# A change to a kernel

A Trainium2 kernel in raw Bass. Each change is traced through the code before it is run; then its result is given, and at the end why.

## The inputs

From the reference program:

~~~python
D_MODEL = 1024
BATCH = 1
SEQ = 512
DEPTH = 2
BRANCH_WIDTH = 512
N_BRANCHES = 3
SWA_Q_HEADS = 8
SWA_KV_HEADS = 2
SWA_GROUP = SWA_Q_HEADS // SWA_KV_HEADS
SWA_HEAD_DIM = BRANCH_WIDTH // SWA_Q_HEADS
WINDOW = 128
N_BUCKETS = 32
MAX_DISTANCE = 128
CONV_CHANNELS = BRANCH_WIDTH
CONV_WIDTH = 31
MLA_HEADS = 8
MLA_Q_RANK = 256
MLA_KV_RANK = 128
MLA_NOPE_DIM = 64
MLA_ROPE_DIM = 32
MLA_V_DIM = BRANCH_WIDTH // MLA_HEADS
ROPE_THETA = 10000.0
Q_BLOCK = 128
D_FF = 4 * D_MODEL
EPS = 1e-6
NEG_INF = -1e30
IN_SPLIT_SIZES = (
    SWA_Q_HEADS * SWA_HEAD_DIM,
    SWA_KV_HEADS * SWA_HEAD_DIM,
    SWA_KV_HEADS * SWA_HEAD_DIM,
    2 * CONV_CHANNELS,
    MLA_Q_RANK,
    MLA_KV_RANK,
    MLA_ROPE_DIM,
    N_BRANCHES * D_MODEL,
)
IN_COLS = sum(IN_SPLIT_SIZES)
IN_SPLIT_POINTS = tuple(sum(IN_SPLIT_SIZES[: i + 1]) for i in range(len(IN_SPLIT_SIZES) - 1))
GRID_W = 64
CTX_LEN = 256
F32 = jnp.float32
A_HEADS = 4
A_QK_DIM = 64
A_V_DIM = 2 * A_QK_DIM
def setup_inputs(seed=0):
    out = dict(first_inputs(seed))
    for name, value in second_inputs(seed + 1).items():
        if name != "x":
            out[name + "_2"] = value
    return out
def setup_inputs(seed=0):
    import zlib
    import numpy as np
    out = dict(_drawn_inputs(seed))
    spreads = {}
    factors = {'swa_sinks': 8.0,
     'g_q_norm': 8.0,
     'g_kv_norm': 5.289,
     'b_dw': 2.92,
     'b_conv_ln': 5.789,
     'l0_norm1_2': 4.492,
     'l0_lam_q1_2': 5.845,
     'l0_lam_k1_2': 3.059,
     'l0_lam_q2_2': 8.0,
     'l0_lam_k2_2': 8.0,
     'l0_subln_2': 5.529,
     'l0_w2_f_2': 8.0,
     'l0_w2_b_2': 8.0,
     'l0_a0_2': 8.0,
     'l0_lnx_w_2': 8.0,
     'l0_lnx_b_2': 30.43,
     'l1_norm1_2': 2.926,
     'l1_norm2_2': 3.063,
     'l1_conv_b_2': 28.349,
     'l1_a_log_f_2': 3.648,
     'l1_d_skip_2': 64.0,
     'l1_ssm_norm_2': 25.604,
     'l1_gk_b_f_2': 8.0,
     'l1_gk_b_b_2': 8.0,
     'l1_gla_norm_2': 8.0,
     'l0_norm2_2': 4.138}
    for name, (base, spread) in spreads.items():
        noise = np.random.default_rng([zlib.crc32(name.encode()), seed]).standard_normal(out[name].shape)
        drawn = base * np.exp(spread * noise) if base else spread * noise
        out[name] = __import__('jax').numpy.asarray(drawn.astype(out[name].dtype))
    for name, factor in factors.items():
        out[name] = (out[name] * factor).astype(out[name].dtype)
    return out
~~~

## The kernel

This version passes the check below. Parts that the changes do not touch are left out, as marked.

~~~python
import math
from contextlib import ExitStack
import numpy as np
import concourse.bass as bass
from concourse import mybir
F32 = mybir.dt.float32
F32R = mybir.dt.float32r
I32 = mybir.dt.int32
ALU = mybir.AluOpType
ACT = mybir.ActivationFunctionType
AX = mybir.AxisListType.X
P = 128
BANK = 512
D_MODEL, SEQ, CTX, DEPTH, D_FF = 1024, 512, 256, 2, 4096
# ... lines 15 to 18 left out
def _const_table():
    parts, at, col = [], {}, 0
# ... lines 21 to 26 left out
        at[name] = (col, a.shape[1])
# ... lines 28 to 38 left out
        for to in (64, 96):
# ... lines 40 to 55 left out
    row, to = i[:, None] % 64, np.arange(64)[None, :]
# ... lines 57 to 60 left out
    for l in range(6):
        b = 1 << l
        pair = row // (2 * b) == to // (2 * b)
        lower, upper = pair & (row // b > to // b), pair & (row // b < to // b)
# ... lines 65 to 87 left out
        self.cleared = None
# ... lines 89 to 99 left out
        self.block = self.cm.__enter__()
        closing = self.closing
        @self.block.gpsimd
        def _(pool):
            for _, handle in closing:
                pool.sem_clear(handle)
# ... lines 106 to 108 left out
        for cm, _ in self.closing:
# ... lines 110 to 129 left out
        at = -(-self.nc.sbuf_base // 32) * 32
# ... lines 131 to 137 left out
        at, width = CONST_AT[name]
# ... lines 139 to 152 left out
class Split:
# ... lines 154 to 180 left out
    def load(self, sp, pair, source):
        sp.dma_start(self.raw[:, pair % 2], source).then_inc(self.landed[pair % 2], 16)
# ... lines 183 to 219 left out
def gemm(kit, name, weights, n_cols, rhs, tokens, evacuate, engine="scalar", following=None, settle=None, **places):
# ... lines 221 to 229 left out
    with Split(kit, name, tokens, **places) as split:
        summed = ph.sem(f"{name}_summed")
        emptied = ph.sem(f"{name}_emptied")
        with ph as block:
            @block.sync
            def _(sp):
                if split.fetch is None:
                    split.load(sp, 0, weights[:, :, 0:256])
                    split.load(sp, 1, weights[:, :, 256:512])
                def turn(i, pairs):
                    for s in range(pairs):
                        sp.wait_ge(split.w_ready, i * 4 + (2 * s - 2))
                        split.load(sp, s, weights[:, :, bass.ds(i * 512 + s * 256, 256)])
                full = n // 4
                if full > 1:
                    with sp.Fori(1, full) as i:
# ... lines 246 to 251 left out
            def _(pe):
# ... lines 253 to 261 left out
                if full > 1:
                    with pe.Fori(1, full) as i:
# ... lines 264 to 269 left out
            def _(act):
# ... lines 271 to 280 left out
                with act.Fori(0, turns) as i:
# ... lines 282 to 284 left out
            def _(dve):
# ... lines 286 to 297 left out
                with dve.Fori(0, turns) as i:
# ... lines 299 to 317 left out
            def _(sp):
                early(sp)
        if store is not None:
            @block.sync
            def _(sp):
                for j in range(tiles):
                    sp.wait_ge(scaled, j + 1)
                    sp.dma_start(store[:, j, :], out[:, j, :]).then_inc(ended, 16)
                sp.wait_ge(ended, 16 * tiles)
        @block.scalar
        def _(act):
            for j in range(tiles):
                act.activation(squares[:, j, 0:tokens], x[:, j, 0:tokens], ACT.Square).then_inc(squared, 1)
            act.activation(kit.stat[:, 63:64], kit.const("ones")[:, 0:1], ACT.Sqrt)
            act.wait_ge(stepped, 1)
            act.activation(stat, stat, ACT.Sqrt).then_inc(rooted, 1)
            if shift:
                for n, (t0, w) in enumerate(spans):
                    for j in range(tiles):
                        act.wait_ge(scaled, n * tiles + j + 1)
                        act.activation(out[:, j, t0:t0 + w], out[:, j, t0:t0 + w], ACT.Identity,
                                       bias=shift(j, n)).then_inc(ended, 1)
# ... lines 340 to 393 left out
def attention(kit, name, units, p_buf, pt_buf, small, beside=()):
# ... lines 395 to 416 left out
    with ph as block:
# ... lines 418 to 453 left out
        def _(dve):
# ... lines 455 to 473 left out
            for u in range(n + 2):
                works = beside[u * len(beside) // n:(u + 1) * len(beside) // n]
# ... lines 476 to 513 left out
            def _(sp):
                early(sp)
        @block.tensor
        def _(pe):
            for b in range(blocks):
                if b >= 8:
                    pe.wait_ge(taken, b - 7)
                for c in range(4):
                    mm = pe.transpose(ps[:, b % 8, c * P:(c + 1) * P], y_tok[:, b, c * P:(c + 1) * P],
                                      kit.const("ident"))
                mm.then_inc(turned, 1)
        @block.vector
        def _(dve):
            for b in range(blocks):
                dve.wait_ge(turned, b + 1)
                src, dst = ps[:, b % 8, :].rearrange("p (c n) -> p c n", c=4), out[:, 0:4, b * P:(b + 1) * P]
                if place:
                    for c in range(4):
                        op = place(dve, c, src[:, c, :], dst[:, c, :], b)
                elif gain is not None:
                    op = dve.tensor_scalar(dst, src, gain, None, ALU.mult)
                else:
                    op = dve.tensor_copy(dst, src)
                op.then_inc(taken, 1)
# ... lines 538 to 547 left out
def opening(kit, d, x2, pack_sb, cols, cvec, cos_sin, bias_dram):
# ... lines 549 to 554 left out
    with ExitStack() as ctx:
# ... lines 556 to 573 left out
        with ph as block:
# ... lines 575 to 596 left out
            def _(pool):
                pool.memset(masked[:, :], MASKED).then_inc(blank, 1)
                pool.memset(cvec[:, :, :], 0.0).then_inc(zeroed, 1)
# ... lines 600 to 616 left out
            def _(pe):
                pe.wait_ge(cut, 2)
                for c in range(chunks):
                    if c % 8 == 0:
                        pe.wait_ge(compared, c // 8 + 1)
                    if c >= 8:
                        pe.wait_ge(taken, c - 7)
                    x = reached[:, c // 8 % 2, c % 8 * BANK:(c % 8 + 1) * BANK]
                    pe.matmul(ps[:, c % 8, :], spread_hi[:, :], x, start=True, stop=False)
                    pe.matmul(ps[:, c % 8, :], spread_lo[:, :], x, start=False, stop=True).then_inc(made, 1)
            @block.vector
            def _(dve):
# ... lines 629 to 659 left out
                freq, quarter, lead = (kit.const("mla_freq", rows)[:, n:n + 1] for n in range(3))
# ... lines 661 to 663 left out
                chain(dve.tensor_scalar(turns[rows, :], angle[rows, :], 1.0 / (2 * math.pi), quarter,
# ... lines 665 to 673 left out
class Gates:
# ... lines 675 to 688 left out
    def load(self, sp, n):
        if n >= GATE_TILES:
            return
        at = AT_CKV + n * P if n < 2 else AT_GATES + (n - 2) * P
        if n >= 2:
            sp.wait_ge(self.ready, n - 1)
        sp.dma_start(self.raw[:, n % 2], self.w_in[:, :, at:at + P]).then_inc(self.landed[n % 2], 16)
# ... lines 696 to 702 left out
    def first(self, sp):
        self.load(sp, 0)
        self.load(sp, 1)
# ... lines 706 to 750 left out
    def sp(self, sp, halves):
        for n in self.finished(halves):
            self.load(sp, n + 4)
# ... lines 754 to 772 left out
def grouped_attention(kit, name, groups, gates, plan, taps, taps_per_group, y, opening=None, beside=None,
# ... lines 774 to 784 left out
        at = u % 2 * 24 + 4 * k
# ... lines 786 to 789 left out
    with ph as block:
# ... lines 791 to 793 left out
        def _(sp):
            for u in range(n + 1):
                gates.sp(sp, plan[u][0])
                gates.sp(sp, plan[u][1])
                if beside:
                    beside.sync(sp, u, adjusted)
            if closing:
                closing(sp)
        @block.tensor
        def _(pe):
            for u in range(n + 1):
# ... lines 805 to 821 left out
                if beside:
                    beside.tensor(pe, u)
# ... lines 824 to 832 left out
                if u >= 1 and u - 1 in lasts:
                    b = lasts.index(u - 1)
# ... lines 835 to 842 left out
        def _(act):
            for u in range(n + 1):
# ... lines 845 to 857 left out
                if beside:
                    beside.scalar(act, u)
# ... lines 860 to 869 left out
                if u >= 1 and u - 1 in lasts:
                    b = lasts.index(u - 1)
# ... lines 872 to 876 left out
        def _(dve):
            chain = Chain(dve, stepped)
            for u in range(n + 1):
# ... lines 880 to 908 left out
                if beside:
                    beside.vector(dve, u)
# ... lines 911 to 947 left out
def window_attention(kit, proj, pack, gates, taps, plan, load_bias, biased, bias, side, u, kpe, cos_sin, y):
# ... lines 949 to 954 left out
    beside = WindowBeside(kit, gates, load_bias, kpe, cos_sin, latent_keys, gated)
    def opening(block):
        @block.sync
        def _(sp):
            gates.load(sp, 2)
            gates.load(sp, 3)
            gates.sp(sp, (0, 1))
        @block.gpsimd
        def _(pool):
            for kb in keys:
                pool.memset(kb[:, 0:P], 0.0)
            pool.memset(values[:, 0, :], 0.0)
            pool.memset(kpe, 0.0)
            pool.memset(u[:, :, 0:TAPS - 1], 0.0).then_inc(padded, 1)
            pool.wait_ge(padded, 1)
            pool.wait_ge(beside.placed, 1)
            for hd in range(1, MLA_HEADS):
                pool.tensor_copy(latent_keys[64:P, hd, :], latent_keys[64:P, 0, :])
        @block.tensor
        def _(pe):
            for b in range(BLOCKS):
                mm = pe.transpose(ps[:, 7, b * P:(b + 1) * P], proj[:, N_V, b * P:(b + 1) * P], kit.const("ident"))
            mm.then_inc(turned, 1)
            gates.multiply(pe, (0, 1))
            pe.wait_ge(padded, 1)
            pe.wait_ge(swapped, 1)
            pe.wait_ge(valued, 2)
        @block.scalar
        def _(act):
            gates.round(act, 0)
            act.activation(keys[1][0:64, P:], proj[64:128, N_K, :], ACT.Copy)
            act.activation(keys[1][64:128, P:], proj[0:64, N_K, :], ACT.Copy).then_inc(swapped, 1)
            gates.round(act, 1)
            for c in range(4):
                act.activation(proj[:, N_U + 4 + c, :], proj[:, N_U + 4 + c, :], ACT.Sigmoid).then_inc(bent, 1)
            gates.act(act, (0, 1))
            act.wait_ge(padded, 1)
# ... lines 992 to 1029 left out
    grouped_attention(kit, "window", groups, gates, plan, taps, 8, y, opening, beside)
# ... lines 1031 to 1041 left out
            def _(sp):
                following(sp)
            @block.scalar
            def _(act):
                for c in range(4):
                    act.wait_ge(centred, c + 1)
                    act.activation(sq[:, c, :], y[:, c, :], ACT.Square).then_inc(squared, 1)
                act.activation(kit.stat[:, 63:64], kit.const("ones")[:, 0:1], ACT.Sqrt)
                act.wait_ge(stepped, 1)
                act.activation(stat, stat, ACT.Sqrt).then_inc(rooted, 1)
                act.activation(kit.stat[:, 62:63], kit.const("ones")[:, 0:1], ACT.Sigmoid)
                for c in range(4):
                    act.wait_ge(normed, c + 1)
                    act.activation(sq[:, c, :], y[:, c, :], ACT.Sigmoid, bias=pack("b_ln", c)).then_inc(bent, 1)
# ... lines 1056 to 1122 left out
        def _(pool):
            pool.wait_ge(q_landed, 96)
            turned = w_q.rearrange("p k h n -> p (k h) n")[:, :, 96:112]
            pool.tensor_scalar(turned, turned, -1.0, None, ALU.mult).then_inc(negated, 1)
# ... lines 1127 to 1245 left out
class MergeLoads:
# ... lines 1247 to 1254 left out
    def weights(self, sp, pair):
        s, t = pair // 4, pair % 4
        sp.dma_start(self.raw[:, pair % 2], self.w_branch[:, 4 * s:4 * s + 4, t * 256:(t + 1) * 256])\
            .then_inc(self.landed[pair % 2], 16)
# ... lines 1259 to 1279 left out
        def _(sp):
            sp.wait_ge(w_ready, 2)
            loads.weights(sp, 2)
            for n in range(3, MERGE_UNITS):
                sp.wait_ge(bent, n - 2)
                loads.logit(sp, n)
                if n % 2 == 0 and n // 2 + 1 < MERGE_UNITS // 2:
                    sp.wait_ge(w_ready, n)
                    loads.weights(sp, n // 2 + 1)
            following(sp)
# ... lines 1290 to 1366 left out
def first_block(kit, x, d, bias_dram, logits, cos_sin, pack2_sb, cvec, mods):
    nc, ph = kit.nc, kit.ph
    with ExitStack() as ctx:
# ... lines 1370 to 1380 left out
        with nc.Fori(0, DEPTH) as layer:
# ... lines 1382 to 1384 left out
                def _(sp):
                    sp.dma_start(pack_sb[:, :], d["pack1"][bass.ds(layer, 1)].rearrange("a p n -> (a p) n"))\
                        .then_inc(loaded, 16)
                    sp.wait_ge(loaded, 16)
# ... lines 1389 to 1406 left out
                    staged = mb("gates_staged", [P, 3, SEQ], F32, attending)
                    side = mb("window_side", [P, 1920], F32, attending)
                    bias = mb("window_bias", [P, 2, SWA_HEADS, 2 * P], F32, attending)
                    flat = proj[:, :, :].rearrange("p k n -> p (k n)")
                    gates = Gates(kit, w_in, (h_hi, h_lo), staged, logits, ys[2][:, 3, :], ys[2][:, 2, :])
                    taps = Taps(kit, pack, u, ys[1])
                    biased, bias_held = zip(*(ph.held_sem(f"bias_landed{s}") for s in range(2)))
                    def load_bias(sp, b):
                        sp.dma_start(bias[:, b % 2, :, :], bias_dram[b].rearrange("h q k -> q h k"))\
                            .then_inc(biased[b % 2], 16)
                    def following(sp):
                        gates.first(sp)
                        load_bias(sp, 0)
                        load_bias(sp, 1)
                    gemm(kit, "project", w_in, 2048, h, SEQ,
                         lambda act, j, banks: act.activation(flat[:, bass.ds(j * SEQ, SEQ)], banks[0], ACT.Copy),
                         fetch=fetch, in_place=h_hi, low_place=h_lo, following=following)
                    ph.live.extend(bias_held)
                    window_attention(kit, proj, pack, gates, taps, window_plan, load_bias, biased, bias, side, u,
                                     ys[2][:, 2, :], cos_sin, ys[0])
                    queries = bias[:, :, :, :].rearrange("p a h n -> p (a h n)").rearrange("p (h n) -> p h n", n=SEQ)
                    latent_prepare(kit, proj, pack, gates, taps, w_q_up, w_kv_up, cos_sin, ys[2], queries)
                    ph.live.append(taps.held)
                    latent_attention(kit, proj, gates, taps, latent_plan, queries, ys[2])
                with ExitStack() as merging:
                    merged = mb("merged", [P, KD, SEQ], F32, merging)
                    with ExitStack() as weighing:
                        slots = mb("gate_logits", [P, 3, SEQ], F32, weighing)
                        bent = mb("gate", [P, 3, SEQ], F32, weighing)
                        product = mb("gated", [P, 2, SEQ], F32, weighing)
                        ys_lo = [mb(f"merge_y_lo{n}", [P, 4, SEQ], F32R, weighing) for n in range(3)]
                        loads = MergeLoads(kit, gates, w_branch, logits)
                        loads.place(slots)
                        fetch = first_weights(kit, "mix_out", w_out)
                        ph.live.extend(gates.held)
                        conv_finish(kit, pack, ys[1], loads)
                        ph.live.extend(loads.held)
                        merge_branches(kit, ys, ys_hi, ys_lo, loads, merged, bent, product, fetch)
                    def add_to_x(dve, j, banks):
                        at = x[:, bass.ds(j, 1), :].rearrange("p a n -> p (a n)")
                        return dve.tensor_tensor(at, at, banks[0], ALU.add)
                    gemm(kit, "mix_out", w_out, D_MODEL, merged[:, :, :], SEQ, add_to_x, engine="vector", fetch=fetch)
            fetch = first_weights(kit, "mlp", w_up)
            norm(kit, "mlp_norm", x, KD, SEQ, lambda j, n: pack("g_mlp", j), h, early=fetch)
            with ExitStack() as modulating:
                at = PACK2_AT["mod_b0"]
                biases = pack2_sb[:, at:at + 96].rearrange("p (a n) -> p a n", a=2)[:, bass.ds(layer, 1), :]
                own = mods[:, bass.ds(layer, 1), :, :].rearrange("p a n e -> p (a n) e")
                modulation = Modulation(kit, modulating, layer_rows(d["mod_w"], layer),
                                        biases.rearrange("p a n -> p (a n)"), cvec, own)
                mlp(kit, "mlp", w_up, w_down, h, SEQ, add_to_x, fetch=fetch, beside=modulation)
                modulation.finish()
            with ph:
                pass
def mlp(kit, name, w_up, w_down, h, tokens, add_to_x, in_place=None, fetch=None, beside=None):
    nc, ph, ps = kit.nc, kit.ph, kit.ps
    quarters, up, tiles = D_FF // 1024, 8, 16
    spans = spans_of(tokens)
    room = 4
    def banks(t):
        b = t % room * len(spans)
        return [ps[:, b + s, 0:w] for s, (_, w) in enumerate(spans)]
    with Split(kit, name, tokens, in_place, fetch=fetch) as split, ExitStack() as ctx:
        def sb(suffix, shape, dtype):
            return ctx.enter_context(nc.sbuf_tensor(f"{name}_{suffix}", shape, dtype))
        hidden_hi, hidden_lo = (sb(n, [P, up, tokens], F32R) for n in ("hidden_hi", "hidden_lo"))
        relu, squares = sb("relu", [P, 2, tokens], F32), sb("squares", [P, tokens], F32)
        summed, relued, squared, rounded, ready, added = (ph.sem(f"{name}_{s}") for s in (
            "summed", "relued", "squared", "hidden_rounded", "hidden_ready", "added"))
        with ph as block:
            @block.sync
            def _(sp):
                def load(q, pair):
                    if pair < 4:
                        split.load(sp, pair, w_up[:, :, bass.ds(q * 1024 + pair * 256, 256)])
                    else:
                        split.load(sp, pair, w_down[:, bass.ds(q * KD, KD), (pair - 4) * 256:(pair - 3) * 256])
                def quarter(q, first):
                    for pair in range(8):
                        if not first or pair >= 2:
# ... lines 1487 to 1494 stand in the diff
                        quarter(q, False)
# ... lines 1496 to 1501 stand in the diff
                    for t in range(tiles):
                        if 4 <= t < 12:
                            pe.wait_ge(relued, q * up + (t - 3))
                        elif t >= 12:
                            pe.wait_ge(added, q * up + (t - 11))
                        elif not first:
                            pe.wait_ge(added, q * up + (t - 3))
                        arriving = None
                        if t == 0 and first:
                            arriving = lambda k: pe.wait_ge(split.x_ready, k + 1)
                        if t == up:
                            arriving = lambda k: pe.wait_ge(ready, q * up + (k + 1))
                        x = (split.x_hi, split.x_lo) if t < up else (hidden_hi, hidden_lo)
                        split.multiply(pe, q, t, x, banks(t), spans, tiles, arriving).then_inc(summed, 1)
                        if beside and t in (5, 10, 15):
                            beside.multiply(pe, q, t // 5 - 1)
                quarter(0, True)
                if beside:
                    for q in range(1, quarters):
                        quarter(q, False)
                else:
                    with pe.Fori(1, quarters) as q:
                        quarter(q, False)
            @block.scalar
            def _(act):
                split.round_weights(act, 0, 0, tiles)
                split.round_x(act, h)
                split.round_weights(act, 0, 1, tiles)
                def quarter(q, first, last):
                    for t in range(tiles):
                        act.wait_ge(summed, q * tiles + (t + 1))
                        if not last or t < tiles - 2:
                            split.round_weights(act, q, t + 2, tiles)
                        if t < up:
                            if not first or t >= 2:
                                act.wait_ge(squared, q * up + (t - 1))
                            for (t0, w), bank in zip(spans, banks(t)):
                                ins = act.activation(relu[:, t % 2, t0:t0 + w], bank, ACT.Relu)
                            ins.then_inc(relued, 1)
                            act.wait_ge(relued, q * up + (t + 1))
                            act.activation(hidden_hi[:, t, :], relu[:, t % 2, :], ACT.Square).then_inc(rounded, 1)
                quarter(0, True, False)
                with act.Fori(1, quarters - 1) as q:
                    quarter(q, False, False)
                quarter(quarters - 1, False, True)
            @block.vector
            def _(dve):
                split.rest_of_weights(dve, 0, 0, tiles)
                split.rest_of_x(dve, h)
                split.rest_of_weights(dve, 0, 1, tiles)
                def quarter(q, first, last):
                    for t in range(tiles):
                        if not last or t < tiles - 2:
                            split.rest_of_weights(dve, q, t + 2, tiles)
                        if t < up:
                            if not first or t >= 1:
                                dve.wait_ge(ready, q * up + t)
                            dve.wait_ge(relued, q * up + (t + 1))
                            dve.tensor_tensor(squares[:, :], relu[:, t % 2, :], relu[:, t % 2, :], ALU.mult)\
                                .then_inc(squared, 1)
                            dve.wait_ge(squared, q * up + (t + 1))
                            dve.wait_ge(rounded, q * up + (t + 1))
                            dve.tensor_tensor(hidden_lo[:, t, :], squares[:, :], hidden_hi[:, t, :].bitcast(F32),
                                              ALU.subtract).then_inc(ready, 1)
                        else:
                            if not first:
                                dve.wait_ge(added, q * up + (t - up + 1 - up))
                            dve.wait_ge(summed, q * tiles + (t + 1))
                            add_to_x(dve, t - up, banks(t)).then_inc(added, 1)
                quarter(0, True, False)
                with dve.Fori(1, quarters - 1) as q:
                    quarter(q, False, False)
                quarter(quarters - 1, False, True)
W = CTX + 1 + SEQ
WS = CTX + 2 + SEQ
T2 = CTX + SEQ
EVEN_A, EVEN_B = 1536, 1792
RW_R, RW_K, RW_V, RW_WA, RW_G = 0, 4, 8, 12, 13
DECAY = -math.exp(-0.5)
LAM_INIT = 0.8 - 0.6 * math.exp(0.0)
GN_EPS = 64e-5
PACK2 = [("mod_b0", 48), ("mod_b1", 48), ("n1_0", 8), ("n2_0", 8), ("n1_1", 8), ("n2_1", 8), ("final", 8),
         ("g_final", 8), ("c", 16), ("lam", 4), ("subln", 1), ("mu", 14), ("w0_f", 4), ("w0_b", 4), ("a0", 4),
         ("k_k", 4), ("k_a", 4), ("r_k", 4), ("lnx_w", 4), ("lnx_b", 4), ("conv_w", 40), ("conv_b", 8),
         ("dt_bias", 16), ("a_log", 16), ("d_skip", 4), ("ssm_norm", 4), ("gk_b", 4), ("gla_norm", 1)]
PACK2_AT = {n: sum(w for _, w in PACK2[:i]) for i, (n, _) in enumerate(PACK2)}
PACK2_WIDTH = sum(w for _, w in PACK2)
class Steps:
    def __init__(self, done, *names):
        self.done, self.names, self.i = done, names, None
    def value(self, turn, name):
        return turn * len(self.names) + (self.names.index(name) + 2)
    def before(self, turn):
        return turn * len(self.names) + 1
def over(column_block, n):
    return column_block.unsqueeze(1).broadcast_to([P, n, column_block.shape[-1]])
def along(columns, n):
    return columns.unsqueeze(2).broadcast_to([columns.shape[0], columns.shape[1], n])
class Modulation:
    def __init__(self, kit, ctx, weights, biases, cvec, mods):
        self.kit, self.weights, self.biases, self.cvec, self.mods = kit, weights, biases, cvec, mods
        self.chunks = ctx.enter_context(kit.nc.sbuf_tensor("mod_chunks", [P, 2, 2, 2048], F32))
        self.landed, held = zip(*(kit.ph.held_sem(f"mod_landed{s}") for s in range(2)))
        self.used, more = kit.ph.held_sem("mod_used")
        self.held = held + (more,)
    def load(self, sp, q, i):
        n = 3 * q + i
        if n >= 2:
            sp.wait_ge(self.used, n - 1)
        sp.dma_start(self.chunks[:, n % 2], self.weights[:, 2 * q:2 * q + 2, i * 2048:(i + 1) * 2048])\
            .then_inc(self.landed[n % 2], 16)
    def multiply(self, pe, q, i):
        n = 3 * q + i
        pe.wait_ge(self.landed[n % 2], 16 * (n // 2 + 1))
        for k in range(2):
            for j in range(4):
                mm = pe.matmul(self.kit.ps[32 * j:32 * j + 32, 4 + i, :], self.cvec[:, 2 * q + k, :],
                               self.chunks[:, n % 2, k, j * 512:(j + 1) * 512],
                               start=(q == 0 and k == 0), stop=(q == 3 and k == 1))
        mm.then_inc(self.used, 1)
    def finish(self):
        kit, ph, ps = self.kit, self.kit.ph, self.kit.ps
        ph.live.extend(self.held)
        rows = self.chunks[:, 0].rearrange("p k n -> p (k n)")[:, 0:1536].rearrange("p (i n) -> p i n", i=3)
        taken, turned = ph.sem("mod_taken"), ph.sem("mod_turned")
        with ph as block:
            @block.scalar
            def _(act):
                for i in range(3):
                    act.activation(rows[:, i, :], ps[:, 4 + i, :], ACT.Copy).then_inc(taken, 1)
            @block.tensor
            def _(pe):
                for i in range(3):
                    pe.wait_ge(taken, i + 1)
                    for b in range(4):
                        mm = pe.transpose(ps[:, i, b * P:(b + 1) * P], rows[:, i, b * P:(b + 1) * P], kit.const("ident"))
                    mm.then_inc(turned, 1)
            @block.vector
            def _(dve):
                for i in range(3):
                    dve.wait_ge(turned, i + 1)
                    for n in range(2):
                        src = ps[:, i, :].rearrange("p (b j e) -> p j b e", b=4, j=4)[:, :, :, n]
                        out = self.mods[:, 16 * i:16 * i + 16, n].rearrange("p (j b) -> p j b", j=4)
                        bias = self.biases[:, 16 * i:16 * i + 16].rearrange("p (j b) -> p j b", j=4)
                        dve.tensor_tensor(out, src, bias, ALU.add)
# ... lines 1648 to 1652 left out
        def _(dve):
            for m, (g, at) in enumerate(((g1, 8), (g2, 32))):
                dve.tensor_scalar(gains[:, m, :, :], mods[:, at:at + 8, :], 1.0, None, ALU.add).then_inc(stepped, 1)
                dve.wait_ge(stepped, 2 * m + 1)
                dve.tensor_tensor(gains[:, m, :, :], gains[:, m, :, :], along(g, 2), ALU.mult).then_inc(stepped, 1)
# ... lines 1658 to 1680 left out
            def _(sp):
                sp.dma_start(axial[:, :], axial_dram).then_inc(loaded, 16)
                sp.wait_ge(loaded, 16)
# ... lines 1684 to 1700 left out
            def _(pool):
                pool.wait_ge(loaded, 16)
                for c in range(8):
                    pool.wait_ge(rotated, c + 1)
                    pool.tensor_tensor(proj[:, c, CTX:], proj[:, c, CTX:], cos, ALU.mult).then_inc(cosined, 1)
# ... lines 1706 to 1723 left out
            def _(act):
                act.wait_ge(lam_summed, 1)
                act.activation(lam[:, 2:4], ps[:, 7, 0:2], ACT.Exp).then_inc(lam_exped, 1)
                for b in range(blocks):
                    act.wait_ge(v_turned, b + 1)
                    act.activation(values[:, b, :], ps[:, 4 + b % 3, :], ACT.Copy).then_inc(v_taken, 1)
# ... lines 1730 to 1775 left out
            def _(act):
                for b in range(blocks):
                    act.activation(squares[:, b, :], y_tok[:, b, :], ACT.Square).then_inc(squared, 1)
                act.activation(kit.stat[:, 63:64], kit.const("ones")[:, 0:1], ACT.Sqrt)
                act.wait_ge(normed, 1)
                act.activation(stats, stats, ACT.Sqrt).then_inc(rooted, 1)
# ... lines 1782 to 1793 left out
        at = PACK2_AT[name] + c
# ... lines 1795 to 1800 left out
        def _(sp):
            for m, (w, rows) in enumerate(((w_dram[0], slice(0, 64)), (w_dram[1], slice(0, 64)),
                                           (w_dram[2], slice(64, 128)))):
                sp.dma_start(w2[rows, m, :], w).then_inc(loaded, 16)
            sp.wait_ge(loaded, 48)
# ... lines 1806 to 1886 left out
def rwkv_scan(kit, f, cum, kk, b_neg, y_out, decays, bearer):
# ... lines 1888 to 1908 left out
        t.before = t.decay[:, :, 0:64] if t.fwd else t.decay[:, :, 1:65]
# ... lines 1910 to 1942 left out
        turn(0, 0, before=False)
        for i in range(1, chunks[0]):
            turn(i, 0)
        turn(0, 1, before=(chunks[0] - 1, 0))
# ... lines 1947 to 1956 left out
        n, at = (CTX // 64, 0) if part == 0 else (SEQ // 64, CTX + 1)
        return i * 64 + at if t.fwd else i * -64 + (at + 64 * (n - 1))
    with ph as block:
        @block.tensor
        def _(pe):
# ... lines 1962 to 2011 left out
            for t in dirs:
                pe.wait_ge(zeroed[dirs.index(t)], 1)
# ... lines 2014 to 2100 left out
        at = PACK2_AT[name] + c
# ... lines 2102 to 2112 left out
        def _(sp):
            sp.dma_start(g2, g2_dram).then_inc(loaded, 16)
            following(sp)
            sp.wait_ge(loaded, 16)
# ... lines 2117 to 2164 left out
        def _(act):
            for c in range(4):
                act.wait_ge(subtracted, c + 1)
                act.activation(sq[:, c, :], centred[:, c, :], ACT.Square).then_inc(squared, 1)
            act.activation(kit.stat[:, 63:64], kit.const("ones")[:, 0:1], ACT.Sqrt)
            act.wait_ge(stepped, 1)
            act.activation(stat, stat, ACT.Sqrt).then_inc(rooted, 1)
            act.wait_ge(stepped, 2)
            for c in range(4):
                act.activation(wide[:, c, :].rearrange("p (n e) -> p n e", e=64), along(by_head[:, c, :], 64),
                               ACT.Copy).then_inc(widened, 1)
# ... lines 2176 to 2223 left out
        at = PACK2_AT[name] + c
        return pack2(slice(at, at + 1))
    def cols(name, n, c=0):
        at = PACK2_AT[name] + c
# ... lines 2228 to 2253 left out
                def _(sp):
                    sp.dma_start(w_small[:, :, 0:16], w_in[:, :, AT_DT:AT_GLA]).then_inc(loaded, 16)
                    sp.dma_start(w_small[:, :, 16:32], w_in[:, :, AT_GD:AT_GD + 16]).then_inc(loaded, 16)
                    sp.wait_ge(loaded, 32)
# ... lines 2258 to 2271 left out
                def _(pool):
                    for at in (0, 2 + CTX, width - 2):
                        ins = pool.memset(raw[:, :, at:at + 2], 0.0)
                    ins.then_inc(padded, 1)
# ... lines 2276 to 2453 left out
            def _(sp):
                following(sp)
            @block.vector
            def _(dve):
                for c in range(4):
                    dve.tensor_tensor(y[:, c, 0:SEQ], y[:, c, 0:SEQ], gate[:, c, :], ALU.mult).then_inc(gated, 1)
        norm(kit, "ssm_group", y[:, 0:4, 0:SEQ], 4, SEQ, lambda j, n: col("ssm_norm", j), y[:, 0:4, 0:SEQ],
             squares=ring[:, 0:4 * SEQ].rearrange("p (c n) -> p c n", c=4), group=2)
def first_write(order, c, i, d):
    other = order[1 - d].index(c)
# ... lines 2464 to 2466 left out
def gla_branch(kit, h, gd, pack2, w_in, gk_up, y, fetch, following):
# ... lines 2468 to 2470 left out
        at = PACK2_AT[name] + c
        return pack2(slice(at, at + n))
    with ExitStack() as ctx:
# ... lines 2474 to 2493 left out
            def _(sp):
                for d in range(2):
                    sp.dma_start(up[:, d, :], gk_up[d]).then_inc(loaded, 16)
                sp.wait_ge(loaded, 32)
            @block.tensor
            def _(pe):
                pe.wait_ge(loaded, 32)
                for m in range(4):
                    for n, (t0, w) in enumerate(spans_of(T2)):
                        mm = pe.matmul(ps[:, 2 * m + n, 0:w], up[:, m // 2, (m % 2) * P:(m % 2 + 1) * P],
                                       gd[0:16, t0:t0 + w], start=True, stop=True)
                    mm.then_inc(summed, 1)
            @block.scalar
            def _(act):
                chain = Chain(act, acts)
                for m in range(4):
                    act.wait_ge(summed, m + 1)
                    for n, (t0, w) in enumerate(spans_of(T2)):
                        ins = act.activation(cum[m // 2][:, m % 2, t0:t0 + w], ps[:, 2 * m + n, 0:w], ACT.Identity,
                                             bias=cols("gk_b", 1, m))
                    chain(ins)
                    chain(act.activation(soft[:, m, :], cum[m // 2][:, m % 2, :], ACT.Abs))
                    chain(act.activation(soft[:, m, :], soft[:, m, :], ACT.Exp, scale=-1.0))
                    act.activation(soft[:, m, :], soft[:, m, :], ACT.Ln, bias=1.0).then_inc(softened, 1)
# ... lines 2518 to 2571 left out
        with ph as block:
            @block.tensor
            def _(pe):
# ... lines 2575 to 2607 left out
                for part, n in parts:
                    with pe.Fori(0, n) as i:
# ... lines 2610 to 2614 left out
            def _(act):
                def step(t, turn, at, part, name):
# ... lines 2617 to 2634 left out
                    else:
                        act.wait_ge(t.pe.done, t.pe.value(turn, "out"))
                        out = outs[dirs.index(t)][:, :, bass.ds(at - CTX, 64)]
# ... lines 2638 to 2645 left out
                for part, n in parts:
                    with act.Fori(0, n) as i:
# ... lines 2648 to 2652 left out
            def _(dve):
# ... lines 2654 to 2690 left out
                for part, n in parts:
                    with dve.Fori(0, n) as i:
# ... lines 2693 to 2700 left out
            def _(sp):
                following(sp)
            @block.vector
            def _(dve):
                for c in range(4):
                    dve.tensor_tensor(y[:, 4 + c, 0:SEQ], y[:, 4 + c, 0:SEQ], y_back[:, c, :], ALU.add)
                for c in range(4):
                    dve.wait_ge(bent, c + 1)
                    dve.tensor_tensor(proj[:, GLA_G + c, CTX:], proj[:, GLA_G + c, CTX:], half[:, c, :], ALU.mult)
            @block.scalar
            def _(act):
                for c in range(4):
                    act.activation(half[:, c, :], proj[:, GLA_G + c, CTX:], ACT.Sigmoid).then_inc(bent, 1)
# ... lines 2714 to 2737 left out
        def shift(which, lat_only=False):
# ... lines 2739 to 2761 left out
                    def _(dve):
                        for at in (0, CTX + 1, W + 1):
                            dve.memset(f[:, :, at:at + 1], 0.0)
# ... lines 2765 to 2822 left out
def build(nc, d):
    with ExitStack() as ctx:
# ... lines 2825 to 2835 left out
        with ExitStack() as first:
            cos_sin = first.enter_context(nc.sbuf_tensor("rope_cos_sin", [P, SEQ], F32))
# ... lines 2838 to 2912 left out
~~~

## The check

Each version is built for the chip and then run in the instruction-level simulator with its race detector on. The run must end, and the outputs must be finite and agree with the reference within bounds. A version can fail by a data race, a semaphore race, a deadlock, NaN or inf, wrong values, a read of memory that it has not written, or a refusal by the build. The simulator fills memory that was never written with NaN and refuses most reads of bytes that still belong to an earlier tile. The race detector takes semaphore waits and drains, with what follows from them, as order. Queue order serves between TensorE's matmuls and transposes, except in the row-tile case below; on another engine it does not order a compute instruction's write after an earlier compute instruction's read, whatever the distance. It also counts as data races, when nothing orders them, two engines on one PSUM bank and 32-partition quadrant, reads included; two matmuls from different row tiles of one tiling mode into one bank and quadrant; and two Pool instructions in which different Q7 cores both read or both write the same 16 partitions, the cores being counted from each operand's start partition. A wait on an engine's compute instruction covers its earlier compute instructions. Most reads of SBUF or PSUM bytes last written under another tensor's name are refused, padding included.

## Change 1, to the kernel above

~~~diff
--- before.py
+++ after.py
@@ -1487,8 +1487,6 @@
                             sp.wait_ge(split.w_ready, q * tiles + (2 * pair - 2))
                         if not first or pair >= 2 or split.fetch is None:
                             load(q, pair)
-                        if beside and pair in (1, 3, 5):
-                            beside.load(sp, q, pair // 2)
                 quarter(0, True)
                 if beside:
                     for q in range(1, quarters):
@@ -1496,6 +1494,12 @@
                 else:
                     with sp.Fori(1, quarters) as q:
                         quarter(q, False)
+            if beside:
+                @block.gpsimd
+                def _(pool):
+                    for q in range(quarters):
+                        for i in range(3):
+                            beside.load(pool, q, i)
             @block.tensor
             def _(pe):
                 def quarter(q, first):
~~~

### Trace

1. The hunks:
 - Hunk 1 removes `beside.load(sp, q, pair // 2)`, which ran after pairs 1, 3 and 5 of each quarter on the sync queue. It touches `mod_chunks`, `mod_landed0/1` and a wait on `mod_used`.
 - Hunk 2 adds a gpsimd function to the same block, only if `beside` is set. It issues `beside.load(pool, q, i)` for q 0..3 and i 0..2. No shape, bank or semaphore is new.

2. Is the same set of loads issued, in the same order? Before, pairs 1, 3, 5 gave `pair // 2` = 0, 1, 2, so n = 3q+i ran 0..11. The new loops also give n = 0..11 in order. The source is `self.weights[:, 2 * q:2 * q + 2, i * 2048:(i + 1) * 2048]` and the destination `self.chunks[:, n % 2]`, both unchanged. That closes the count.

3. Does any slot get overwritten while it is still read?
 - n=0 and n=1 wait for nothing and fill slots 0 and 1.
 - n=2 waits `used >= 1`. That comes from the last matmul of multiply 0 and covers the earlier ones; slot 0 is then free.
 - n=6 waits `used >= 5`, so multiply 4, the reader of slot 0, is done.
 - n=11 waits `used >= 10`, so multiply 9, the reader of slot 1, is done.
 Write after read is ordered in every case.

4. Can two DMAs in flight fill one landed semaphore together? The Trainium skill's DMA page warns that partial increments of a later DMA can satisfy the wait meant for an earlier one. Load 2 shares `landed[0]` with load 0. Load 2 is issued only after `used >= 1`, and multiply 0 increments that after `wait_ge(landed[0], 16)`, the full count. For n=11 the PE wait is 16*(5+1)=96, and six loads of 16 give 96. At most one DMA per semaphore is outstanding, so this holds on the software path too, where all 16 engines post.

5. Is there a cycle?
 - PE runs multiplies at t = 5, 10, 15 of each quarter: n=0 at q=0, t=5, and n=11 at q=3, t=15.
 - Pool needs only `used`; it waits on no `w_ready`. Load 2 waits for multiply 0, which needs load 0, already issued.
 - The last is load 11 behind multiply 9, which needs load 9, issued behind multiply 7. Each edge goes back to a smaller n.
 - Sync now waits only for weights, so its remaining loads depend on less than before. No cycle.

6. Does the pool queue already hold work here? The phase entry registers `pool.sem_clear(handle)` for `closing`. Other phases, such as `opening` with its `pool.memset(masked...)`, add a second gpsimd function after it, so registering both is accepted. Might a clear hit `mod_landed` or `mod_used`? They are held, and only `finish` does `ph.live.extend(self.held)`, after the mlp block. The clears also stand before the loads on the same queue. The allocator lines are left out; the printed lines show no overlap.

7. Is the DMA legal from Pool? SBUF is the destination, and the chunks are F32. The declaration of `mod_w` is left out, but a plain sync DMA carried it before, and by the Trainium skill's DMA page casts belong only to the gpsimd path, so nothing gets narrower. Each partition moves two runs of 8 KiB, 128*2 = 256 runs per load, far from a ring filled with tiny descriptors. The source depends on `layer`, from `nc.Fori`, the loop over all the engines' blocks. Whether Pool's form of this dynamic address has a special limit is not printed.

8. Is the end of the phase covered? PE waits for the full landed counts of loads 10 and 11 before its last two multiplies. No DMA is therefore outstanding when `finish` reuses `self.chunks[:, 0]` as `rows`. The next layer's loads 0 and 1 come after the blocks of `finish` and of later phases.

9. Does Pool collide with other engines? DVE in a two-port mode can delay descriptor writing, as the skill's SBUF page says. That costs time and changes no order. PSUM banks 4 to 6 are written by the same matmuls in the same PE order as before.

10. Weighing: the riskiest new access is the Pool-issued write into `chunks[:, n % 2]` for n >= 2, closed by `sp.wait_ge(self.used, n - 1)`, which the moved call carries with it on whichever engine it receives. What remains is a refusal of the dynamic Pool DMA by the build, for which no printed line speaks. The forecast is that the version passes.

Verdict before the run: it passes the check (chance of passing: 90 in 100).

### Result

The version failed with a semaphore race.

~~~text
SemaphoreRace: Pool (I-7912) drains, which waits for semaphore $237 mod_landed0_137 to reach 192, the software DGE's count for the DMAs it queued on it, but the semaphore is at 96 after being decremented or cleared without a dma_reset: on hardware Pool is still waiting (dma_reset the semaphore before clearing it).
~~~

## Trying a fix

The message says that a Pool drain wants `mod_landed0` at 192, the software DGE's count, while it stands at 96. Even n (0, 2, 4, 6, 8, 10) gives six loads of 16 on `landed[0]` per layer, so 96; `DEPTH` 2 makes 192. `finish` puts the held semaphores into `ph.live`, and the later `pool.sem_clear(handle)` returns the semaphore to 0 between layers. Pool's own count is not cleared. `beside.load(pool, q, i)` set this off: on sync no such count was kept. `mod_landed1`, with six odd loads, has the same slip. Clearing must stay, because the waits restart at 16 each layer. A repair can reset the DMA count before the clear; the shared clearing loop does so for both semaphores.

~~~diff
--- before.py
+++ after.py
@@ -103,4 +103,5 @@
         def _(pool):
             for _, handle in closing:
+                pool.dma_reset(range(handle.num, handle.num + 1))
                 pool.sem_clear(handle)
         return self.block
~~~

With the reset directly before the clear on the same queue, count and semaphore both restart at 0, and the second layer ends at 96 against 96. All loads have landed by then, since the tensor engine waits for both full counts. The loads stay on Pool. `dma_reset` takes a range of semaphore numbers, here one long; that the handle offers its number as `num` is not printed. A reset of semaphores that no Pool DMA used is the other risk. Chance of passing: 72 in 100.

The patched version passed the check.

The run confirms that resetting before the clear removes the fault; the patched version was not run on a chip. It cures the fault and gives up no part of the change: the loads stay on Pool. The loop also resets semaphores that held no Pool DMA, which is more than needed. How `ph.live` becomes `closing` is in left-out lines; that a reset in this loop removed the fault speaks for that link. A reset of `self.landed` alone in `finish` is another place, untested.

## Why change 1 failed

A DMA issued from Pool goes through the software DGE, which keeps its own count for each semaphore, and `sem_clear` does not lower that count. The rule comes from the message, which says that on hardware Pool is still waiting. Before the change the same clears were safe, because the loads were issued from sync, a hardware DGE queue, which adds nothing to the software count.

The trace in hindsight. Step 6 is the false step. It asked "Might a clear hit `mod_landed` or `mod_used`?" and closed with "They are held, and only `finish` does `ph.live.extend(self.held)`, after the mlp block." That rules out a clear during the loads, but handing them over is likely what makes the semaphores clearable afterwards. "The clears also stand before the loads on the same queue" considered one pass, and clearing was assumed harmless whichever DGE counts on the semaphore.

Step 8 named "The next layer's loads 0 and 1" and checked only the buffer, with no count carried into the second layer.

Step 4's arithmetic is right within one layer, but its phrase "this holds on the software path too" covers partial increments only. Step 7 looked at what Pool's DMA can carry and not at its bookkeeping. The deciding steps 2 and 3 hold. Step 5 is right that the loads form no cycle, but its "Pool needs only `used`" leaves out the drain that the message names, in which Pool waits for `mod_landed0` too. Step 10 ranked a refusal of the dynamic DMA as the remaining risk; the patched version, which keeps that DMA on Pool, was built and passed.

To carry over. When a DMA is issued from Pool, as after a move from a sync or scalar queue, follow its completion semaphore past the phase: if it is decremented or cleared, as between the turns of a layer loop, without a `dma_reset` before that, compare the total that the software DGE has queued with the value left in the semaphore.
